# A change to a kernel

A Trainium2 kernel in raw Bass. Each change is traced through the code before it is run; then its result is given, and at the end why.

## The inputs

From the reference program:

~~~python
D_MODEL = 1024
BATCH = 1
SEQ = 512
DEPTH = 2
CTX_LEN = 256
GRID_W = 64
MIX_W = D_MODEL
N_GROUPS = 4
GROUP_W = MIX_W // N_GROUPS
IN_W = 8 * GROUP_W
NA_HEADS = 4
NA_HEAD_DIM = GROUP_W // NA_HEADS
NA_ROWS = 8
NA_COLS = 16
CONV_K = 3
FOURIER_HEADS = 4
FOURIER_DIM = GROUP_W // FOURIER_HEADS
S5_CH = 16
S5_GROUPS = GROUP_W // S5_CH
S5_STATE = 64
PEER_HEADS = 8
PEER_KEYS = 128
PEER_EXPERTS = PEER_KEYS * PEER_KEYS
PEER_TOPK = 16
PEER_QDIM = 256
PEER_HALF = PEER_QDIM // 2
PEER_CHUNK = 128
N_MOD = 6
EPS = 1e-6
NEG = -1e30
kernel_name = "hybrid_natten_conv_fnet_s5_peer_dit"
_drawn_inputs = setup_inputs
def setup_inputs(seed: int = 0) -> dict:
    key = jax.random.key(seed)
    ks = iter(jax.random.split(key, 40))
    f32 = jnp.float32
    def nrm(shape, s):
        return jax.random.normal(next(ks), shape, f32) * s
    D = D_MODEL
    n_idx = jnp.arange(S5_STATE, dtype=f32)
    return {
        "x": nrm((BATCH, SEQ, D), 1.0),
        "c": nrm((BATCH, D), 1.0),
        "ctx": nrm((BATCH, CTX_LEN, D), 1.0),
        "c_ctx": nrm((D,), 1.0),
        "ada_w": nrm((DEPTH, D, N_MOD * D), 0.5 * D ** -0.5),
        "ada_b": nrm((DEPTH, N_MOD * D), 0.02),
        "norm1_g": 1.0 + nrm((DEPTH, D), 0.02),
        "norm2_g": 1.0 + nrm((DEPTH, D), 0.02),
        "w_in": nrm((DEPTH, D, IN_W), D ** -0.5),
        "na_rpb": nrm((DEPTH, NA_HEADS, 2 * NA_ROWS - 1, 2 * NA_COLS - 1), 0.02),
        "conv_w": nrm((DEPTH, CONV_K, GROUP_W), CONV_K ** -0.5),
        "s5_a_re": -0.5 + nrm((DEPTH, 2, S5_GROUPS, S5_STATE), 0.01),
        "s5_a_im": math.pi * n_idx + nrm((DEPTH, 2, S5_GROUPS, S5_STATE), 0.01),
        "s5_b_re": nrm((DEPTH, 2, S5_GROUPS, S5_STATE, S5_CH), (2.0 * S5_CH) ** -0.5),
        "s5_b_im": nrm((DEPTH, 2, S5_GROUPS, S5_STATE, S5_CH), (2.0 * S5_CH) ** -0.5),
        "s5_c_re": nrm((DEPTH, 2, S5_GROUPS, S5_CH, S5_STATE), (2.0 * S5_STATE) ** -0.5),
        "s5_c_im": nrm((DEPTH, 2, S5_GROUPS, S5_CH, S5_STATE), (2.0 * S5_STATE) ** -0.5),
        "s5_log_dt": jax.random.uniform(next(ks), (DEPTH, 2, S5_GROUPS), f32,
                                        minval=math.log(1e-3), maxval=math.log(1e-1)),
        "s5_d": nrm((DEPTH, GROUP_W), 1.0),
        "s5_w_glu": nrm((DEPTH, GROUP_W, GROUP_W), GROUP_W ** -0.5),
        "grp_g": 1.0 + nrm((DEPTH, N_GROUPS, GROUP_W), 0.02),
        "w_out": nrm((DEPTH, MIX_W, D), MIX_W ** -0.5),
        "peer_wq": nrm((DEPTH, D, PEER_HEADS * PEER_QDIM), D ** -0.5),
        "peer_keys": nrm((DEPTH, PEER_HEADS, 2, PEER_KEYS, PEER_HALF), PEER_HALF ** -0.5),
        "peer_u": nrm((DEPTH, PEER_EXPERTS, D), D ** -0.5),
        "peer_v": nrm((DEPTH, PEER_EXPERTS, D), 1.0),
        "final_g": 1.0 + nrm((D,), 0.02),
    }
def setup_inputs(seed=0):
    import zlib
    import numpy as np
    out = dict(_drawn_inputs(seed))
    spreads = {}
    factors = {}
    for name, (base, spread) in spreads.items():
        noise = np.random.default_rng([zlib.crc32(name.encode()), seed]).standard_normal(out[name].shape)
        drawn = base * np.exp(spread * noise) if base else spread * noise
        out[name] = __import__('jax').numpy.asarray(drawn.astype(out[name].dtype))
    for name, factor in factors.items():
        out[name] = (out[name] * factor).astype(out[name].dtype)
    return out
~~~

## The kernel

This version passes the check below. Parts that the changes do not touch are left out, as marked.

~~~python
import math
from contextlib import ExitStack
import numpy as np
import concourse.bass as bass
from concourse import mybir
F32 = mybir.dt.float32
U32 = mybir.dt.uint32
ALU = mybir.AluOpType
ACT = mybir.ActivationFunctionType
AX = mybir.AxisListType
P = 128
D = 1024
KC = D // P
SEQ, CTX = 512, 256
TOK = SEQ + CTX
NT, NTL = TOK // P, SEQ // P
DEPTH = 2
N_MOD = 6
GW = 256
NH, DH = 4, 64
GRID_W, ROWS = 64, SEQ // 64
BASE = 64
NS = 10
UNITS = 16
# ... lines 25 to 29 left out
SH1, SC1, G1, SH2, SC2, G2 = range(N_MOD)
class Signal:
    def __init__(self, sem):
        self.sem, self.n = sem, 0
    def on(self, ins, by=1):
        ins.then_inc(self.sem, by)
        self.n += by
        return self.n
def done(eng, signal, ins):
    eng.wait_ge(signal.sem, signal.on(ins))
class Machine:
    def __init__(self, nc, ctx):
# ... lines 42 to 52 stand in the diff
        self.ring = ctx.enter_context(nc.sbuf_tensor("ring", [P, RING * 2 * D], F32))
        self.seeds = ctx.enter_context(nc.sbuf_tensor("s5_seeds", [P, NS, 3, UNITS], F32))
        self.tmp = ctx.enter_context(nc.sbuf_tensor("s5_tmp", [P, 16, UNITS], F32))
        self.big = ctx.enter_context(nc.sbuf_tensor("big", [P, HALVES * TOK], F32))
        self.bank = [ctx.enter_context(nc.psum_tensor(f"bank{i}", [P, 512], F32)) for i in range(8)]
# ... lines 58 to 61 left out
class Stage:
    def __init__(self, m, last=False):
        self.m, self.nc, self.stack, self.last = m, m.nc, ExitStack(), last
        m.stages += 1
    def __enter__(self):
        return self
    def __exit__(self, *e):
        return self.stack.__exit__(*e)
    def sem(self, name):
        sem = self.stack.enter_context(self.nc.semaphore(name))
        self.m.spent.append(sem.num)
        return Signal(sem)
    def sb(self, name, shape, dtype=F32):
        return self.stack.enter_context(self.nc.sbuf_tensor(f"{name}_{self.m.stages}", shape, dtype))
    def block(self):
        return self.stack.enter_context(self.nc.Block(no_gpsimd_drain=not self.last))
def bcast(ap, shape):
    return ap.broadcast_to(shape)
def stage_clear(m):
    with m.nc.Block(no_gpsimd_drain=True) as block:
        @block.gpsimd
# ... lines 83 to 132 stand in the diff
                    sp.dma_start(ring[:, j, :, :], w[:, :, bass.ds((i + 1) * (W * 512) + 512 * j, 512)]) \
# ... lines 134 to 139 stand in the diff
                    pe.wait_ge(ev.sem, b - 3)
                for k in range(KC):
# ... lines 142 to 184 stand in the diff
            for c in range(2):
                act.wait_ge(self.turned.sem, 2 * i + c + 1)
                bank = m.bank[self.banks[(2 * i + c) % len(self.banks)]]
                self.copied.on(m.nc.scalar.activation(self.ht[:, 4 * c:4 * c + 4, t * P:(t + 1) * P],
# ... lines 189 to 195 stand in the diff
        for t in self.tiles:
            st = t // NTL
            done(dve, self.scaled, V.scalar_tensor_tensor(out=m.h[:, t, :], in0=m.x[:, t, :], scalar=ssq[:, t:t + 1],
                                                          in1=self.rows[:, st, self.sc, :], op0=ALU.mult, op1=ALU.mult))
            self.h_done.on(V.tensor_tensor(m.h[:, t, :], m.h[:, t, :], self.rows[:, st, self.sh, :], ALU.add))
        dve.wait_ge(self.h_done.sem, n)
    def tensor(self, pe):
        m, banks = self.m, self.banks
        for i, t in enumerate(self.tiles):
            pe.wait_ge(self.h_done.sem, i + 1)
            for c in range(2):
                u = 2 * i + c
                if u >= len(banks):
                    pe.wait_ge(self.copied.sem, u - len(banks) + 1)
# ... lines 210 to 213 left out
        pe.wait_ge(self.copied.sem, 2 * len(self.tiles))
class Project:
    def __init__(self, s, m, w_view, groups, ht, places, banks):
        self.m, self.w, self.groups, self.ht, self.places, self.banks = m, w_view, groups, ht, places, banks
        self.loaded = [s.sem(f"w_loaded{j}") for j in range(len(places))]
        self.used, self.multiplied, self.copied = s.sem("w_used"), s.sem("product_done"), s.sem("product_copied")
        self.u_pe = self.u_act = 0
    def outs(self, g):
        _col, dst, feat, spans = self.groups[g]
# ... lines 223 to 225 left out
    def sync(self, sp):
        W = len(self.places)
# ... lines 228 to 231 left out
    def tensor_group(self, pe, g):
        nc, W, NB = self.m.nc, len(self.places), len(self.banks)
        w = self.places[g % W]
        pe.wait_ge(self.loaded[g % W].sem, 16 * (g // W + 1))
        for _dst, b, t0, n in self.outs(g):
            if self.u_pe >= NB:
                pe.wait_ge(self.copied.sem, self.u_pe - NB + 1)
# ... lines 239 to 248 left out
        for dst, _b, _t0, n in self.outs(g):
# ... lines 250 to 253 left out
def stage_inputs(m, a, l, rows, groups, w_view, ht, seeds, tmp, wide, lc, base):
    nc = m.nc
    with Stage(m) as s:
        norm = Norm(s, m, rows, SC1, SH1, ht, list(range(NT)), (0, 1, 2, 3))
# ... lines 258 to 260 left out
        block = s.block()
        @block.sync
# ... lines 263 to 268 stand in the diff
            for g in range(len(groups)):
                proj.scalar_group(act, g)
        @block.vector
        def _(dve):
            norm.vector(dve)
            s5.vector(dve)
        @block.tensor
        def _(pe):
            norm.tensor(pe)
# ... lines 278 to 284 stand in the diff
        bias = s.sb("pos_bias", [P, NH, 16, GRID_W])
        falling = ht[:, 0:6, :].rearrange("p k t -> p (k t)")[:, 0:NH * 16 * GRID_W] \
            .rearrange("p (h j c) -> p h j c", h=NH, j=16)
        flip = s.sb("flip", [P, P])
        mask = s.sb("col_mask", [P, GRID_W])
        sc = s.sb("scores", [P, SCORE_BUFS, TOK])
        pt = s.sb("probs_T", [P, 2, TOK])
        st = s.sb("softmax_stats", [P, 4, 4])
        loads, biased, turned = s.sem("bias_loaded"), s.sem("bias_masked"), s.sem("bias_turned")
# ... lines 294 to 299 stand in the diff
        pad, rows = 2 * GRID_W - 1, 17
        block = s.block()
        scaled = [sum(1 + (t < NTL) for t, _h in todo[:i + 1]) for i in range(N)]
# ... lines 303 to 305 left out
        def _(sp):
            loads.on(sp.dma_start(mask[:, :], a["col_mask"]), 16)
            loads.on(sp.dma_start(flip[:, :], a["flip"]), 16)
            for h in range(NH):
                for half in range(2):
                    src = bass.AP(tensor=a["rpb"].tensor,
# ... lines 312 to 317 stand in the diff
                dve.wait_ge(loads.sem, loads.n)
                for b in range(2 * NH):
                    h, j = b // 2, 8 * (b % 2)
                    dve.wait_ge(turned.sem, b + 1)
# ... lines 322 to 324 left out
                dve.wait_ge(biased.sem, 2 * NH)
            def finish(i):
                t, h = todo[i]
                dve.wait_ge(ex.sem, i + 1)
                rc.on(nc.vector.reciprocal(st[:, i % 4, 2:3], st[:, i % 4, 1:2]))
                dve.wait_ge(om.sem, i + 1)
# ... lines 331 to 333 left out
            for i, (t, h) in enumerate(todo):
# ... lines 335 to 337 left out
                if i >= SCORE_BUFS:
                    dve.wait_ge(tp.sem, i - SCORE_BUFS + 1)
# ... lines 340 to 378 left out
        def _(pe):
# ... lines 380 to 398 left out
            def transpose(i):
                t, _h = todo[i]
                pe.wait_ge(ex.sem, i + 1)
                if i >= 1:
                    pe.wait_ge(pc.sem, 2 * i - 1)
                for n in range(0 if t < NTL else NTL, NT):
                    dst = turned_bank(i, n // NTL)[:, (n % NTL) * P:(n % NTL + 1) * P]
                    last = nc.tensor.transpose(dst, sc[:, i % SCORE_BUFS, n * P:(n + 1) * P], m.ident[:, :])
                tp.on(last)
# ... lines 408 to 421 left out
            for i in range(N):
# ... lines 423 to 427 left out
                if i == n_ctx - 2:
                    pe.wait_ge(pc.sem, 2 * (i + 1))
                    turn_bias()
# ... lines 431 to 445 stand in the diff
        @block.vector
        def _(dve):
            for n in range(2):
                ch.on(nc.vector.memset(z[:, n, :], 0.0))
            dve.wait_ge(ch.sem, ch.n)
            dve.wait_ge(loads.sem, 16)
            for f in range(2):
                for st, t0, n in spans:
                    z0 = t0 + 1 + 2 * st
                    t = slice(t0, t0 + n)
                    done(dve, ch, nc.vector.tensor_tensor(z[:, f, z0:z0 + n], cc[:, f, t], cx[:, f, t], ALU.mult))
                    done(dve, ch, nc.vector.tensor_scalar(cx[:, f, t], z[:, f, z0 - 1:z0 - 1 + n], w[:, f, 0:1], None, ALU.mult))
                    for j in (1, 2):
                        done(dve, ch, nc.vector.scalar_tensor_tensor(out=cx[:, f, t], in0=z[:, f, z0 - 1 + j:z0 - 1 + j + n],
                                                                     scalar=w[:, f, j:j + 1], in1=cx[:, f, t],
                                                                     op0=ALU.mult, op1=ALU.add))
# ... lines 462 to 496 stand in the diff
                for lt in range(n // P):
                    last = nc.tensor.matmul(m.bank[i % 4][:, :n], fz[:, t0 // P + lt, f * P:(f + 1) * P],
                                            tab[st][:, lt, c, :], start=(lt == 0), stop=(lt == n // P - 1))
                mm.on(last)
            pe.wait_ge(cp.sem, len(first))
            for i, t in enumerate(tiles):
                if i >= 4:
                    pe.wait_ge(oc.sem, i - 3)
# ... lines 505 to 512 stand in the diff
                act.wait_ge(mm.sem, i + 1)
                cp.on(nc.scalar.activation(pf[:, f, c, t0:t0 + n], m.bank[i % 4][:, :n], ACT.Copy))
# ... lines 515 to 520 stand in the diff
class S5Weights:
    def __init__(self, s, m, a, l, seeds, tmp, wide, lc, base):
        self.m, self.a, self.l = m, a, l
        self.seeds, self.tmp, self.wide, self.lc, self.base = seeds, tmp, wide, lc, base
        self.pr = s.sb("s5_params", [P, 3, UNITS])
        self.bw = s.sb("s5_b", [P, 2, UNITS, 16])
        self.cw = s.sb("s5_c", [P, 2, UNITS, 16])
        self.bb = s.sb("s5_b_bar", [P, 3, UNITS, 16])
        self.bt = s.sb("base_tmp", [P, 2, UNITS, BASE // 2])
        self.loads, self.chain, self.placed = s.sem("s5_loaded"), s.sem("s5_chain"), s.sem("s5_placed")
# ... lines 531 to 535 left out
    def vector(self, dve):
        V = self.m.nc.vector
        ch, wd, loads, K = self.chain, self.placed, self.loads, 10
# ... lines 539 to 580 left out
        for _ in range(K):
# ... lines 582 to 635 left out
        while n < BASE:
            c0, s0 = base[:, 0, :, 0:n], base[:, 1, :, 0:n]
            E = [bcast(seeds[:, j, q, :].unsqueeze(2), [P, UNITS, n]) for q in range(2)]
            t0, t1 = bt[:, 0, :, 0:n], bt[:, 1, :, 0:n]
# ... lines 640 to 644 left out
def stage_s5(m, a, l, u, y, tiles, seeds, radius, wide, lc, base, ht):
    nc = m.nc
    order = [d * 8 + 4 * f + j for f in range(2) for d in range(2) for j in range(4)]
    with Stage(m) as s:
        tab = ht[:, 0:4, :].rearrange("p (a c) t -> p a c t", a=2)
        bu = ht[:, 4:8, :].rearrange("p (a c) t -> p a c t", a=2)
        wr, g_, pr = (m.part(i, "q t", q=q, t=TOK) for i, q in ((0, 2), (2 * TOK, 2), (4 * TOK, 4)))
        yf = m.part(8 * TOK, "f t", f=2, t=TOK)
        gl, sg = (m.part(10 * TOK + i * 2 * GW, "f n", f=2, n=GW) for i in (0, 1))
# ... lines 654 to 659 stand in the diff
        sk, ge, gm, gt, si, go = (s.sem(n) for n in ("skip_added", "gelu_done", "glu_mm", "gelu_T", "sigmoid_done",
                                                     "glu_done"))
        drive = [[m.bank[3 * i + j] for j in range(3)] for i in range(2)]
        read_lat, read_ctx = m.bank[6], m.bank[7]
        block = s.block()
        @block.sync
        def _(sp):
            loads.on(sp.dma_start(dsk[:, :], a["s5_d"][l]), 16)
            loads.on(sp.dma_start(gl, a["s5_w_glu"][l].rearrange("(f p) n -> p f n", p=P)), 16)
        @block.gpsimd
        def _(pool):
            G = nc.gpsimd
            for i, un in enumerate(order):
# ... lines 673 to 678 left out
                while n < TOK:
                    w = min(n, TOK - n)
                    E = [seeds[:, j, q, un:un + 1] for q in range(3)]
                    for out, a0, e0, a1, e1 in ((c, c, 0, sn, 2), (sn, c, 1, sn, 0)):
                        tch.on(G.tensor_scalar(tt_[:, 0, :w], a0[:, 0:w], E[e0], 1.0, ALU.mult, ALU.mult))
                        done(pool, tch, G.tensor_scalar(tt_[:, 1, :w], a1[:, 0:w], E[e1], 1.0, ALU.mult, ALU.mult))
                        last = G.tensor_tensor(out[:, n:n + w], tt_[:, 0, :w], tt_[:, 1, :w], ALU.add)
# ... lines 686 to 690 left out
        def _(pe):
# ... lines 692 to 736 left out
            pe.wait_ge(loads.sem, loads.n)
            for i, t in enumerate(tiles):
                if i >= 2:
                    pe.wait_ge(go.sem, i - 1)
# ... lines 741 to 749 left out
        def _(act):
            for k in range(2):
                act.wait_ge(tp.sem, k + 1)
                lbc.on(act.activation(lb[:, 4 * k:4 * k + 4, :], m.bank[k][:, :].rearrange("p (b n) -> p b n", b=4), ACT.Copy))
            for i in range(UNITS):
                act.wait_ge(bm.sem, i + 1)
                if i >= 2:
                    act.wait_ge(ch.sem, 8 * (i - 2) + 4)
                for c in range(2):
# ... lines 759 to 764 stand in the diff
                ge.on(nc.scalar.activation(pr[:, f, :], yf[:, f, :], ACT.Gelu_apprx_tanh))
            for i, t in enumerate(tiles):
                act.wait_ge(gm.sem, i + 1)
                if i >= 2:
                    act.wait_ge(go.sem, i - 1)
                si.on(nc.scalar.activation(sg[:, i % 2, :], m.bank[i % 2][:, 0:GW], ACT.Sigmoid))
        @block.vector
        def _(dve):
            V = nc.vector
            dve.wait_ge(loads.sem, loads.n)
            for i, un in enumerate(order):
# ... lines 776 to 791 left out
                dve.wait_ge(ch.sem, ch.n)
# ... lines 793 to 810 left out
def stage_merge(m, a, l, rows, y, yt, tiles):
    nc = m.nc
    n = len(tiles)
# ... lines 814 to 823 stand in the diff
        def _(sp):
            g_in.on(sp.dma_start(gg[:, :], a["grp_g"][l:l + 1, :].broadcast_to([P, D])), 16)
            w_in.on(sp.dma_start(w[:, :, :], a["w_out"][l].rearrange("(k p) n -> p k n", p=P)), 16)
# ... lines 827 to 835 stand in the diff
                for c in range(2):
                    act.wait_ge(tp.sem, 2 * i + c + 1)
# ... lines 838 to 847 stand in the diff
            dve.wait_ge(g_in.sem, 16)
            for t in tiles:
# ... lines 850 to 853 left out
            for i, t in enumerate(tiles):
                for c in range(2):
                    dve.wait_ge(mm.sem, 2 * i + c + 1)
                    cols = slice(512 * c, 512 * c + 512)
# ... lines 858 to 861 left out
        def _(pe):
            for i, t in enumerate(tiles):
                pe.wait_ge(yn.sem, 4 * (i + 1))
                for c in range(2):
                    u = 2 * i + c
                    if u >= 4:
                        pe.wait_ge(ev.sem, u - 3)
# ... lines 869 to 873 left out
            for i, t in enumerate(tiles):
                pe.wait_ge(ev.sem, 2 * (i + 1))
# ... lines 876 to 885 left out
def stage_peer(m, a, l, rows, ht, w_view, tiles):
    nc = m.nc
    uv = a[f"peer_uv{l}"]
    with Stage(m) as s:
# ... lines 890 to 896 stand in the diff
                       (4, 5, 6, 7))
        keys = s.sb("keys_T", [P, HALVES, PK])
# ... lines 899 to 913 left out
        junk = s.sb("dot_products", [P, 2, D], mybir.dt.bfloat16)
        dot, act_ = s.sb("dots", [P, 2, 2]), s.sb("gelu_dots", [P, 2, 2])
        diag = s.sb("diag_w", [P, 2, 2, P])
        hcur = s.sb("h_cur", [P, D])
        k_in = s.sem("keys_loaded")
        gathered, before = m.gathered, m.gathered[0].n
# ... lines 920 to 926 stand in the diff
        block = s.block()
        class chain:
            def __init__(self, dve):
                self.dve, self.n = dve, 0
                dve.sem_clear(ch.sem)
            def __call__(self, ins):
                ins.then_inc(ch.sem, 1)
                self.n += 1
                self.dve.wait_ge(ch.sem, self.n)
        def topk_half(dve, t, h, z):
            c = chain(dve)
            if z == 0:
                dve.wait_ge(sc.sem, t * PH + (h + 1))
                dve.sem_inc(begun.sem, 1)
# ... lines 941 to 1005 left out
        def vector_tile(dve, t, stream, with_next):
# ... lines 1007 to 1032 left out
                    gates_norm(dve, t + 1)
                if with_next and p == 4 * PH + 8:
                    publish(dve, 0)
# ... lines 1036 to 1041 stand in the diff
                c(V.tensor_tensor(prod[:, cols], acc[j][:, :], m.gate2[:, stream, cols], ALU.mult))
            acc_free.on(V.tensor_tensor(xt, xt, prod[:, :], ALU.add))
        def stage_scores_act(act, t, h):
            act.wait_ge(tk.sem, t * PH + (h + 1))
            qc.on(nc.scalar.activation(qs[:, h % 2, :, :], qt[:, 2 * h:2 * h + 2, bass.ds(t * P, P)], ACT.Copy))
        def scalar_tile(act, t, with_next):
            for p in range(PAIRS):
                if with_next and p % 4 == 0 and p < 4 * PH:
                    stage_scores_act(act, t + 1, p // 4)
                act.wait_ge(dots.sem, t * PAIRS + (p + 2))
# ... lines 1052 to 1057 stand in the diff
        def scores(pe, t, h):
            pe.wait_ge(qc.sem, t * PH + (h + 1))
# ... lines 1060 to 1063 left out
        def tensor_tile(pe, t, with_next):
            for p in range(PAIRS):
# ... lines 1066 to 1068 left out
                if p == 0:
                    pe.wait_ge(acc_free.sem, t + 1)
# ... lines 1071 to 1076 left out
        turn = min(n - 1, NTL)
# ... lines 1078 to 1083 left out
        def _(sp):
            sp.dma_start(keys[:, :, :], a["peer_keys"][l]).then_inc(k_in.sem, 16)
            proj.sync(sp)
        @block.gpsimd
        def _(pool):
            every_tile(pool, lambda t, st, nxt: pool_tile(pool, t))
            for g in gathered:
                g.n += n * 16 * SLOTS // RING
        @block.vector
        def _(dve):
            norm.vector(dve)
            dve.sem_inc(tk.sem, 2)
            dve.sem_inc(dots.sem, 1)
            dve.sem_inc(acc_free.sem, 1)
            for part in range(4 * PH):
                topk_part(dve, 0, part)
            gates_shift(dve, 0)
            gates_norm(dve, 0)
            publish(dve, 0)
            every_tile(dve, lambda t, st, nxt: vector_tile(dve, t, st, nxt))
        @block.scalar
        def _(act):
            norm.scalar(act)
            for h in range(PH):
                proj.scalar_group(act, h)
# ... lines 1109 to 1114 stand in the diff
            norm.tensor(pe)
            for h in range(PH):
                proj.tensor_group(pe, h)
                if h == 0:
                    pe.wait_ge(k_in.sem, 16)
                scores(pe, 0, h)
            pe.sem_inc(used.sem, PRIME)
            every_tile(pe, lambda t, st, nxt: tensor_tile(pe, t, nxt))
# ... lines 1123 to 1131 stand in the diff
            sp.dma_start(fg[:, :], a["final_g"].broadcast_to([P, D])).then_inc(g_in.sem, 16)
            for t in range(NTL):
                sp.wait_ge(fo.sem, t + 1)
                sp.dma_start(out[t * P:(t + 1) * P, :], m.h[:, t, :]).then_inc(st.sem, 16)
# ... lines 1136 to 1148 stand in the diff
            dve.wait_ge(g_in.sem, 16)
            for t in range(NTL):
                fo.on(nc.vector.scalar_tensor_tensor(out=m.h[:, t, :], in0=m.x[:, t, :], scalar=ssq[:, t:t + 1],
                                                     in1=fg[:, :], op0=ALU.mult, op1=ALU.mult))
def build(nc, a, out, until=None):
    count = [0]
    def go(stage, *args):
        count[0] += 1
        if until is None or count[0] <= until:
# ... lines 1158 to 1164 stand in the diff
            tiles = every if l < DEPTH - 1 else every[:NTL]
            out_spans = spans[:2 if l < DEPTH - 1 else 1]
            view = lambda w: w[l].rearrange("(k p) n -> p k n", p=P)
            ht = m.ring[:, 0:KC * TOK].rearrange("p (k t) -> p k t", k=KC)
            rows = m.ring[:, KC * TOK:].rearrange("p (s j d) -> p s j d", s=2, j=N_MOD - 1)
# ... lines 1170 to 1173 left out
            q, k, cb, cc, cx, su = (m.part(i * 2 * TOK, "f t", f=2, t=TOK) for i in (0, 1, 2, 3, 4, 7))
            v, fz = (m.part(i * 2 * TOK, "t n", t=NT, n=GW) for i in (5, 6))
            go(stage_inputs, m, a, l, rows,
               [(7, su, True, spans), (0, q, True, out_spans), (1, k, True, spans), (2, v, False, every),
# ... lines 1178 to 1186 stand in the diff
            if l < DEPTH - 1:
                go(stage_clear, m)
        if until is None:
            stage_final(m, a, out)
def constants():
# ... lines 1192 to 1202 left out
    chan = np.zeros((P, 2, P), np.float32)
    c, sn = dft(DH, 1.0)
# ... lines 1205 to 1217 stand in the diff
    }
def layouts(x, c, ctx, c_ctx, ada_w, ada_b, norm1_g, norm2_g, w_in, na_rpb, conv_w, s5_a_re, s5_a_im, s5_b_re,
# ... lines 1220 to 1254 left out
~~~

## The check

Each version is built for the chip and then run in the instruction-level simulator with its race detector on. The run must end, and the outputs must be finite and agree with the reference within bounds. A version can fail by a data race, a semaphore race, a deadlock, NaN or inf, wrong values, a read of memory that it has not written, or a refusal by the build. The simulator fills memory that was never written with NaN and refuses most reads of bytes that still belong to an earlier tile. The race detector takes semaphore waits and drains, with what follows from them, as order. Queue order serves between TensorE's matmuls and transposes, except in the row-tile case below; on another engine it does not order a compute instruction's write after an earlier compute instruction's read, whatever the distance. It also counts as data races, when nothing orders them, two engines on one PSUM bank and 32-partition quadrant, reads included; two matmuls from different row tiles of one tiling mode into one bank and quadrant; and two Pool instructions in which different Q7 cores both read or both write the same 16 partitions, the cores being counted from each operand's start partition. A wait on an engine's compute instruction covers its earlier compute instructions. Most reads of SBUF or PSUM bytes last written under another tensor's name are refused, padding included.

## Change 1, to the kernel above

~~~diff
--- before.py
+++ after.py
@@ -42,11 +42,14 @@
         self.nc = nc
         self.stages = 0
         self.gathered = [Signal(ctx.enter_context(nc.semaphore(f"gathered{j}"))) for j in range(RING)]
+        self.rows_in = Signal(ctx.enter_context(nc.semaphore("rows_loaded")))
+        self.mod = [nc.dram_tensor(f"mod_rows{l}", (2, N_MOD * D), F32).ap() for l in range(DEPTH)]
         self.spent = []
         self.x = ctx.enter_context(nc.sbuf_tensor("x_stream", [P, NT, D], F32))
         self.ident = ctx.enter_context(nc.sbuf_tensor("ident", [P, P], F32))
         self.cond = ctx.enter_context(nc.sbuf_tensor("cond_silu", [P, KC, 2], F32))
-        self.pick = ctx.enter_context(nc.sbuf_tensor("pick_stream", [2, 2, P], F32))
+        self.ssq = ctx.enter_context(nc.sbuf_tensor("x_squares", [P, NT], F32))
+        self.gsq = ctx.enter_context(nc.sbuf_tensor("group_squares", [P, NT, 4], F32))
         self.iota = ctx.enter_context(nc.sbuf_tensor("iota16", [P, TOPK], F32))
         self.gate2 = ctx.enter_context(nc.sbuf_tensor("gate2_rows", [P, 2, D], F32))
         self.h = ctx.enter_context(nc.sbuf_tensor("h_tok", [P, NT, D], F32))
@@ -83,50 +86,42 @@
         def _(pool):
             pool.sem_clear(range(min(m.spent), max(m.spent) + 1))
     m.spent.clear()
-def stage_load(m, a):
-    nc = m.nc
-    with Stage(m) as s:
-        loads, c_in, c_out = s.sem("loads_done"), s.sem("cond_loaded"), s.sem("silu_done")
-        raw = s.sb("cond_raw", [P, KC, 2])
-        block = s.block()
-        @block.sync
-        def _(sp):
-            c_in.on(sp.dma_start(raw[:, :, :], a["cond"]), 16)
-            loads.on(sp.dma_start(m.x[:, :NTL, :], a["x"].rearrange("(t p) d -> p t d", p=P)), 16)
-            loads.on(sp.dma_start(m.x[:, NTL:, :], a["ctx"].rearrange("(t p) d -> p t d", p=P)), 16)
-            loads.on(sp.dma_start(m.ident[:, :], a["ident"]), 16)
-            loads.on(sp.dma_start(m.pick[:, :, :], a["pick"]), 16)
-            loads.on(sp.dma_start(m.iota[:, :], a["iota"]), 16)
-            sp.wait_ge(loads.sem, loads.n)
-        @block.scalar
-        def _(act):
-            act.wait_ge(c_in.sem, 16)
-            c_out.on(nc.scalar.activation(m.cond[:, :, :], raw[:, :, :], ACT.Silu))
 def stage_modulation(m, a, l, rows, ht):
     nc = m.nc
     NB = N_MOD * D // 512
     W = 3
+    PER = D // 512
     with Stage(m) as s:
         ring = m.part(0, "w k n", w=W, k=KC, n=512)
         mod = s.sb("mod", [2, N_MOD, D])
+        raw, junk = s.sb("cond_raw", [P, KC, 2]), s.sb("squares", [P, D])
         bias = m.h[0:2, :, :]
         gains = ht[0:2, 0:4, :].rearrange("a k t -> a (k t)")[:, 0:2 * D].rearrange("a (g d) -> a g d", g=2)
         w_in = [s.sem(f"ada_w_loaded{j}") for j in range(W)]
-        small = s.sem("bias_loaded")
-        mm, ev, chain, bc, cp = (s.sem(n) for n in ("mod_mm", "mod_evac", "mod_rows", "row_mm", "row_copied"))
+        small, c_in, c_out, x_in, sq = (s.sem(n) for n in ("bias_loaded", "cond_loaded", "silu_done", "x_loaded",
+                                                           "squares_done"))
+        mm, ev, vec, wr = (s.sem(n) for n in ("mod_mm", "mod_evac", "vector_done", "mod_written"))
         w = a["ada_w"][l].rearrange("(k p) n -> p k n", p=P)
         modv = mod[:, :, :].rearrange("a j d -> a (j d)")
         biasv = bias[:, :, :].rearrange("a j d -> a (j d)")
-        rowv = rows[:, :, :, :].rearrange("p s j d -> p s (j d)")
         block = s.block()
         @block.sync
         def _(sp):
-            for r in range(2):
-                small.on(sp.dma_start(bias[r:r + 1, :, :].rearrange("a j d -> a (j d)"), a["ada_b"][l:l + 1, :]), 16)
-                small.on(sp.dma_start(gains[r:r + 1, 0, :], a["norm1_g"][l:l + 1, :]), 16)
-                small.on(sp.dma_start(gains[r:r + 1, 1, :], a["norm2_g"][l:l + 1, :]), 16)
+            if l == 0:
+                c_in.on(sp.dma_start(raw[:, :, :], a["cond"]), 16)
             for j in range(W):
                 sp.dma_start(ring[:, j, :, :], w[:, :, 512 * j:512 * (j + 1)]).then_inc(w_in[j].sem, 16)
+                if j == 0:
+                    for r in range(2):
+                        small.on(sp.dma_start(bias[r:r + 1, :, :].rearrange("a j d -> a (j d)"),
+                                              a["ada_b"][l:l + 1, :]), 16)
+                        small.on(sp.dma_start(gains[r:r + 1, 0, :], a["norm1_g"][l:l + 1, :]), 16)
+                        small.on(sp.dma_start(gains[r:r + 1, 1, :], a["norm2_g"][l:l + 1, :]), 16)
+            if l == 0:
+                x_in.on(sp.dma_start(m.x[:, :NTL, :], a["x"].rearrange("(t p) d -> p t d", p=P)), 16)
+                x_in.on(sp.dma_start(m.x[:, NTL:, :], a["ctx"].rearrange("(t p) d -> p t d", p=P)), 16)
+                x_in.on(sp.dma_start(m.ident[:, :], a["ident"]), 16)
+                x_in.on(sp.dma_start(m.iota[:, :], a["iota"]), 16)
             with sp.Fori(0, NB // W - 1) as i:
                 for j in range(W):
                     sp.wait_ge(mm.sem, i * W + (j + 1))
@@ -134,6 +129,8 @@
                       .then_inc(w_in[j].sem, 16)
         @block.tensor
         def _(pe):
+            if l == 0:
+                pe.wait_ge(c_out.sem, 1)
             for b in range(NB):
                 pe.wait_ge(w_in[b % W].sem, 16 * (b // W + 1))
                 if b >= 4:
@@ -142,43 +139,48 @@
                     last = nc.tensor.matmul(m.bank[b % 4][0:2, :], m.cond[:, k, :], ring[:, b % W, k, :],
                                             start=(k == 0), stop=(k == KC - 1))
                 mm.on(last)
-            pe.wait_ge(chain.sem, 2)
-            for st in range(2):
-                for b in range(NB):
-                    n = st * NB + b
-                    if n >= 4:
-                        pe.wait_ge(cp.sem, n - 3)
-                    bc.on(nc.tensor.matmul(m.bank[4 + n % 4][:, :], m.pick[:, st, :], modv[:, 512 * b:512 * b + 512],
-                                           start=True, stop=True))
         @block.vector
         def _(dve):
             dve.wait_ge(small.sem, small.n)
             for b in range(NB):
+                j = b // PER
                 dve.wait_ge(mm.sem, b + 1)
                 ev.on(nc.vector.tensor_tensor(modv[:, 512 * b:512 * b + 512], m.bank[b % 4][0:2, :],
                                               biasv[:, 512 * b:512 * b + 512], ALU.add))
-            dve.wait_ge(ev.sem, NB)
-            for j, g in ((SC1, 0), (SC2, 1)):
-                chain.on(nc.vector.scalar_tensor_tensor(out=mod[:, j, :], in0=mod[:, j, :], scalar=1.0,
-                                                        in1=gains[:, g, :], op0=ALU.add, op1=ALU.mult))
+                if b % PER == PER - 1:
+                    dve.wait_ge(ev.sem, b + 1)
+                    if j in (SC1, SC2):
+                        vec.on(nc.vector.scalar_tensor_tensor(out=mod[:, j, :], in0=mod[:, j, :], scalar=1.0,
+                                                              in1=gains[:, j // SC2, :], op0=ALU.add, op1=ALU.mult))
+                    else:
+                        vec.on(dve.nop())
         @block.scalar
         def _(act):
-            for n in range(2 * NB):
-                st, b = divmod(n, NB)
-                act.wait_ge(bc.sem, n + 1)
-                dst = rowv[:, st, 512 * b:512 * b + 512] if b < 10 else m.gate2[:, st, 512 * (b - 10):512 * (b - 9)]
-                cp.on(nc.scalar.activation(dst, m.bank[4 + n % 4][:, :], ACT.Copy))
+            if l == 0:
+                act.wait_ge(c_in.sem, 16)
+                c_out.on(nc.scalar.activation(m.cond[:, :, :], raw[:, :, :], ACT.Silu))
+                act.wait_ge(x_in.sem, x_in.n)
+                for t in range(NT):
+                    done(act, sq, nc.scalar.activation(junk[:, :], m.x[:, t, :], ACT.Square, accum_out=m.ssq[:, t:t + 1]))
+            for j in range(N_MOD):
+                act.wait_ge(vec.sem, j + 1)
+                cols = slice(j * D, (j + 1) * D)
+                wr.on(act.dma_start(m.mod[l][:, cols], mod[:, j, :]), 16)
+                act.wait_ge(wr.sem, wr.n)
+                for st in range(2):
+                    dst = rows[:, st, j, :] if j < G2 else m.gate2[:, st, :]
+                    m.rows_in.on(act.dma_start(dst, m.mod[l][st:st + 1, cols].broadcast_to([P, D])), 16)
+                if j == SC1:
+                    first_norm = m.rows_in.n
+            act.wait_ge(m.rows_in.sem, first_norm)
 class Norm:
-    def __init__(self, s, m, rows, sc, sh, ht, tiles, banks, junk=None):
+    def __init__(self, s, m, rows, sc, sh, ht, tiles, banks):
         self.m, self.rows, self.sc, self.sh, self.ht, self.tiles, self.banks = m, rows, sc, sh, ht, tiles, banks
-        self.junk, self.ssq = junk or s.sb("squares", [P, D]), s.sb("ssq", [P, NT])
-        self.squared, self.mean, self.root, self.h_done, self.turned, self.copied, self.scaled = (
-            s.sem(n) for n in ("squares_done", "mean_done", "root_done", "h_done", "h_transposed", "hT_copied", "h_scaled"))
+        self.ssq = m.ssq
+        self.mean, self.root, self.h_done, self.turned, self.copied, self.scaled = (
+            s.sem(n) for n in ("mean_done", "root_done", "h_done", "h_transposed", "hT_copied", "h_scaled"))
     def scalar(self, act):
         m, n, ssq = self.m, len(self.tiles), self.ssq
-        for t in self.tiles:
-            done(act, self.squared, m.nc.scalar.activation(self.junk[:, :], m.x[:, t, :], ACT.Square,
-                                                           accum_out=ssq[:, t:t + 1]))
         act.wait_ge(self.mean.sem, 2)
         self.root.on(m.nc.scalar.activation(ssq[:, :n], ssq[:, :n], ACT.Sqrt))
         for i, t in enumerate(self.tiles):
@@ -189,7 +191,6 @@
                                                       bank[:, :].rearrange("p (k n) -> p k n", k=4), ACT.Copy))
     def vector(self, dve):
         m, n, ssq, V = self.m, len(self.tiles), self.ssq, self.m.nc.vector
-        dve.wait_ge(self.squared.sem, n)
         done(dve, self.mean, V.tensor_scalar(ssq[:, :n], ssq[:, :n], 1.0 / D, EPS, ALU.mult, ALU.add))
         self.mean.on(V.reciprocal(ssq[:, :n], ssq[:, :n]))
         dve.wait_ge(self.root.sem, 1)
@@ -263,6 +264,7 @@
         def _(sp):
             s5.sync(sp)
             proj.sync(sp)
+            sp.wait_ge(m.rows_in.sem, m.rows_in.n)
         @block.scalar
         def _(act):
             norm.scalar(act)
@@ -278,7 +280,7 @@
             for g in range(len(groups)):
                 proj.tensor_group(pe, g)
 SCORE_BUFS = 3
-def stage_attention(m, a, l, qt, kt, v, y, tiles, ht):
+def stage_attention(m, a, l, qt, kt, v, y, tiles, ht, tables):
     nc = m.nc
     scale = DH ** -0.5
     with Stage(m) as s:
@@ -294,6 +296,7 @@
         sm, tp, om = s.sem("scores_mm"), s.sem("probs_transposed"), s.sem("out_mm")
         sb_, mx, rc, od = s.sem("scores_biased"), s.sem("max_done"), s.sem("sum_inverted"), s.sem("out_done")
         ex, pc = s.sem("exp_done"), s.sem("probsT_copied")
+        tables_in = s.sem("dft_loaded")
         context = [(t, h) for t in tiles[NTL:] for h in range(NH)]
         todo = context + [(t, h) for t in tiles[:NTL] for h in range(NH)]
         n_ctx, N = len(context), len(todo)
@@ -312,6 +315,10 @@
                                   offset=((l * NH + h) * rows + 1 - half) * pad,
                                   ap=[[1, GRID_W], [pad, 16], [1, GRID_W]])
                     loads.on(sp.dma_start(falling[64 * half:64 * half + 64, h, :, :], src), 16)
+            sp.wait_ge(turned.sem, 2 * NH)
+            for name, dst in tables[:2 if n_ctx else 1] + tables[2:]:
+                tables_in.on(sp.dma_start(dst, a[name]), 16)
+            sp.wait_ge(tables_in.sem, tables_in.n)
         @block.vector
         def _(dve):
             def mask_bias():
@@ -431,15 +438,19 @@
             weighted(N - 1)
 def spans_of(tiles):
     return [(0, 0, SEQ)] + ([(1, SEQ, CTX)] if len(tiles) > NTL else [])
-def stage_conv(m, a, l, cb, cc, cx, y, tiles):
+def stage_conv_fourier(m, a, l, cb, cc, cx, fz, y, tiles, tables):
     nc = m.nc
     with Stage(m) as s:
         z = s.sb("conv_z", [P, 2, TOK + 4])
         w = s.sb("conv_w", [P, 2, 3])
+        pf = s.sb("dft_positions", [P, 2, 2, TOK])
+        tab, ch_ = [dst for _name, dst in tables[:2]], tables[2][1]
         loads, ch, fin = s.sem("conv_w_loaded"), s.sem("conv_chain"), s.sem("conv_done")
-        tp, cp = s.sem("conv_transposed"), s.sem("conv_copied")
+        tp, cv = s.sem("conv_transposed"), s.sem("conv_copied")
+        mm, cp, om, oc = (s.sem(n) for n in ("pos_mm", "pos_copied", "chan_mm", "four_copied"))
         spans = spans_of(tiles)
         block = s.block()
+        first = [(st, t0, n, f, c) for st, t0, n in spans for f in range(2) for c in range(2)]
         @block.sync
         def _(sp):
             loads.on(sp.dma_start(w[:, :, :], a["conv_w"][l]), 16)
@@ -462,35 +473,6 @@
                     fin.on(nc.vector.tensor_tensor(cx[:, f, t], cx[:, f, t], cb[:, f, t], ALU.mult))
         @block.tensor
         def _(pe):
-            pe.wait_ge(fin.sem, 2 * len(spans))
-            for i, t in enumerate(tiles):
-                for f in range(2):
-                    last = nc.tensor.transpose(m.bank[i][:, f * P:(f + 1) * P], cx[:, f, t * P:(t + 1) * P], m.ident[:, :])
-                tp.on(last)
-        @block.scalar
-        def _(act):
-            for i, t in enumerate(tiles):
-                act.wait_ge(tp.sem, i + 1)
-                cp.on(nc.scalar.activation(y[:, t, GW:2 * GW], m.bank[i][:, 0:GW], ACT.Copy))
-def stage_fourier(m, a, fz, y, tiles):
-    nc = m.nc
-    with Stage(m) as s:
-        tab = [s.sb("dft_lat", [P, NTL, 2, SEQ]), s.sb("dft_ctx", [P, NT - NTL, 2, CTX])]
-        ch = s.sb("dft_channels", [P, 2, P])
-        pf = s.sb("dft_positions", [P, 2, 2, TOK])
-        loads, mm, cp, om, oc = (s.sem(n) for n in ("dft_loaded", "pos_mm", "pos_copied", "chan_mm", "four_copied"))
-        spans = spans_of(tiles)
-        block = s.block()
-        first = [(st, t0, n, f, c) for st, t0, n in spans for f in range(2) for c in range(2)]
-        @block.sync
-        def _(sp):
-            loads.on(sp.dma_start(ch[:, :, :], a["dft_chan"]), 16)
-            loads.on(sp.dma_start(tab[0][:, :, :, :], a["dft_lat"]), 16)
-            if len(spans) > 1:
-                loads.on(sp.dma_start(tab[1][:, :, :, :], a["dft_ctx"]), 16)
-        @block.tensor
-        def _(pe):
-            pe.wait_ge(loads.sem, loads.n)
             for i, (st, t0, n, f, c) in enumerate(first):
                 if i >= 4:
                     pe.wait_ge(cp.sem, i - 3)
@@ -505,8 +487,15 @@
                 for f in range(2):
                     for c in range(2):
                         last = nc.tensor.matmul(m.bank[4 + i % 4][:, f * P:(f + 1) * P], pf[:, f, c, t * P:(t + 1) * P],
-                                                ch[:, c, :], start=(c == 0), stop=(c == 1))
+                                                ch_[:, c, :], start=(c == 0), stop=(c == 1))
                 om.on(last)
+            pe.wait_ge(fin.sem, 2 * len(spans))
+            for i, t in enumerate(tiles):
+                if i >= 4:
+                    pe.wait_ge(cv.sem, i - 3)
+                for f in range(2):
+                    last = nc.tensor.transpose(m.bank[i % 4][:, f * P:(f + 1) * P], cx[:, f, t * P:(t + 1) * P], m.ident[:, :])
+                tp.on(last)
         @block.scalar
         def _(act):
             for i, (st, t0, n, f, c) in enumerate(first):
@@ -515,6 +504,9 @@
             for i, t in enumerate(tiles):
                 act.wait_ge(om.sem, i + 1)
                 oc.on(nc.scalar.activation(y[:, t, 2 * GW:3 * GW], m.bank[4 + i % 4][:, 0:GW], ACT.Copy))
+            for i, t in enumerate(tiles):
+                act.wait_ge(tp.sem, i + 1)
+                cv.on(nc.scalar.activation(y[:, t, GW:2 * GW], m.bank[i % 4][:, 0:GW], ACT.Copy))
 def reversed_columns(ap3, f, n):
     v = ap3[:, f, n - 1:n]
     return bass.AP(tensor=v.tensor, offset=v.offset, ap=[v.ap[0], [-1, n]])
@@ -654,6 +646,8 @@
         lb = s.sb("s5_b_lhsT", [P, 8, P])
         dsk = s.sb("s5_d", [P, 2])
         tt_ = s.sb("table_tmp", [P, 2, 256])
+        junk, sq = s.sb("group_squares_junk", [P, GW]), s.sem("group_squares")
+        finished = [(t, g) for t in tiles for g in range(3)]
         loads, tp, lbc, tb, bm, be, ch, pd, ym, tch = (s.sem(n) for n in (
             "s5w_loaded", "b_transposed", "b_copied", "table_done", "drive_mm", "drive_copied", "scan_chain",
             "products_done", "readout_done", "table_chain"))
@@ -759,6 +753,9 @@
                     act.activation(bu[:, i % 2, c, 0:CTX], drive[i % 2][2][:, c * CTX:(c + 1) * CTX], ACT.Copy)
                     last = act.activation(bu[:, i % 2, c, CTX:TOK], drive[i % 2][c][:, :], ACT.Copy)
                 be.on(last)
+                for t, g in finished[len(finished) * i // UNITS:len(finished) * (i + 1) // UNITS]:
+                    done(act, sq, nc.scalar.activation(junk[:, :], y[:, t, g * GW:(g + 1) * GW], ACT.Square,
+                                                       accum_out=m.gsq[:, t, g:g + 1]))
             act.wait_ge(ym.sem, UNITS)
             for f in range(2):
                 act.wait_ge(sk.sem, 2 * (f + 1))
@@ -814,10 +811,10 @@
     with Stage(m) as s:
         w = m.part(0, "k d", k=KC, d=D)
         gg = s.sb("group_gains", [P, D])
-        junk, ssq = s.sb("g_squares", [P, GW]), s.sb("g_ssq", [P, NT, 4])
+        junk, ssq = s.sb("squares", [P, D]), m.gsq
         prod = s.sb("gated", [P, D])
         w_in, g_in = s.sem("w_out_loaded"), s.sem("gains_loaded")
-        sq, ms, rt, yn, tp, ev, mm, add = (s.sem(x) for x in ("g_squares_done", "g_mean", "g_root", "y_normed",
+        sq, xsq, ms, rt, yn, tp, ev, mm, add = (s.sem(x) for x in ("g_squares_done", "x_squares_done", "g_mean", "g_root", "y_normed",
                                                               "y_transposed", "y_copied", "out_mm", "x_added"))
         block = s.block()
         @block.sync
@@ -827,9 +824,8 @@
         @block.scalar
         def _(act):
             for t in tiles:
-                for g in range(4):
-                    done(act, sq, nc.scalar.activation(junk[:, :], y[:, t, g * GW:(g + 1) * GW], ACT.Square,
-                                                       accum_out=ssq[:, t, g:g + 1]))
+                done(act, sq, nc.scalar.activation(junk[:, 0:GW], y[:, t, 3 * GW:4 * GW], ACT.Square,
+                                                   accum_out=ssq[:, t, 3:4]))
             act.wait_ge(ms.sem, 2)
             rt.on(nc.scalar.activation(ssq[:, :n, :], ssq[:, :n, :], ACT.Sqrt))
             for i, t in enumerate(tiles):
@@ -838,10 +834,13 @@
                     ev.on(nc.scalar.activation(yt[:, 4 * c:4 * c + 4, t * P:(t + 1) * P],
                                                m.bank[(2 * i + c) % 4][:, :].rearrange("p (k n) -> p k n", k=4),
                                                ACT.Copy))
+            for i, t in enumerate(tiles):
+                act.wait_ge(add.sem, 4 * (i + 1))
+                done(act, xsq, nc.scalar.activation(junk[:, :], m.x[:, t, :], ACT.Square, accum_out=m.ssq[:, t:t + 1]))
         @block.vector
         def _(dve):
             V = nc.vector
-            dve.wait_ge(sq.sem, 4 * n)
+            dve.wait_ge(sq.sem, n)
             done(dve, ms, V.tensor_scalar(ssq[:, :n, :], ssq[:, :n, :], 1.0 / GW, EPS, ALU.mult, ALU.add))
             ms.on(V.reciprocal(ssq[:, :n, :], ssq[:, :n, :]))
             dve.wait_ge(rt.sem, 1)
@@ -890,7 +889,7 @@
         ring = m.ring[:, :].rearrange("p (r d) -> p r d", r=RING)
         qt = m.part(0, "b t", b=HALVES, t=TOK)
         prod = s.sb("gated_experts", [P, D])
-        norm = Norm(s, m, rows, SC2, SH2, ht, tiles, (0, 1, 2, 3), junk=prod)
+        norm = Norm(s, m, rows, SC2, SH2, ht, tiles, (0, 1, 2, 3))
         spans = [(0, SEQ), (SEQ, CTX)][:1 if len(tiles) <= NTL else 2]
         proj = Project(s, m, w_view, [(h, qt[:, 2 * h:2 * h + 2, :], True, spans) for h in range(PH)], ht,
                        [rows[:, st, SH1:SC1 + 1, :].rearrange("p j (k n) -> p (j k) n", n=GW) for st in range(2)],
@@ -920,7 +919,7 @@
         ready, dots, gel, dg, used = (s.sem(x) for x in ("idx_ready", "dots_done", "gelu_done", "diag_done", "pair_used"))
         ch, issued, begun, acc_free = s.sem("topk_chain"), s.sem("pairs_begun"), s.sem("topk_begun"), s.sem("acc_free")
         qc, sc, tk = s.sem("q_staged"), s.sem("scores_done"), s.sem("scores_read")
-        ex, exi = s.sem("gates_exp"), s.sem("gates_shifted")
+        ex, exi, sq = s.sem("gates_exp"), s.sem("gates_shifted"), s.sem("x_squares_done")
         acc = [m.bank[0], m.bank[1]]
         n = len(tiles)
         V = nc.vector
@@ -1036,6 +1035,7 @@
             spread(PAIRS - 1)
             c = chain(dve)
             dve.wait_ge(used.sem, t * PAIRS + (PRIME + PAIRS))
+            dve.wait_ge(sq.sem, t + 1)
             xt = m.x[:, bass.ds(t, 1), :].rearrange("p a d -> p (a d)")
             for j in range(2):
                 cols = slice(512 * j, 512 * j + 512)
@@ -1052,6 +1052,9 @@
                 gel.on(nc.scalar.activation(act_[:, p % 2, :], dot[:, p % 2, :], ACT.Gelu_apprx_tanh))
                 if with_next and p == 4 * PH + 3:
                     exp_gates(act, t + 1)
+            act.wait_ge(acc_free.sem, t + 2)
+            sq.on(nc.scalar.activation(prod[:, :], m.x[:, bass.ds(t, 1), :].rearrange("p a d -> p (a d)"), ACT.Square,
+                                       accum_out=m.ssq[:, bass.ds(t, 1)]))
         def exp_gates(act, t):
             act.wait_ge(exi.sem, t + 1)
             ex.on(nc.scalar.activation(gate_next[:, :, :], gate_next[:, :, :], ACT.Exp))
@@ -1109,6 +1112,7 @@
                 act.wait_ge(proj.copied.sem, proj.u_act)
                 stage_scores_act(act, 0, h)
             exp_gates(act, 0)
+            act.sem_inc(sq.sem, 1)
             every_tile(act, lambda t, st, nxt: scalar_tile(act, t, nxt))
         @block.tensor
         def _(pe):
@@ -1123,9 +1127,8 @@
 def stage_final(m, a, out):
     nc = m.nc
     with Stage(m, last=True) as s:
-        fg, junk, ssq = s.sb("final_gain", [P, D]), s.sb("f_squares", [P, D]), s.sb("f_ssq", [P, NTL])
-        g_in, sq, ms, rt, fo, st = (s.sem(x) for x in ("final_gain_loaded", "f_squares_done", "f_mean", "f_root",
-                                                       "final_done", "stored"))
+        fg, ssq = s.sb("final_gain", [P, D]), m.ssq[:, 0:NTL]
+        g_in, ms, rt, fo, st = (s.sem(x) for x in ("final_gain_loaded", "f_mean", "f_root", "final_done", "stored"))
         block = s.block()
         @block.sync
         def _(sp):
@@ -1136,13 +1139,10 @@
             sp.wait_ge(st.sem, 16 * NTL)
         @block.scalar
         def _(act):
-            for t in range(NTL):
-                done(act, sq, nc.scalar.activation(junk[:, :], m.x[:, t, :], ACT.Square, accum_out=ssq[:, t:t + 1]))
             act.wait_ge(ms.sem, 2)
             rt.on(nc.scalar.activation(ssq[:, :], ssq[:, :], ACT.Sqrt))
         @block.vector
         def _(dve):
-            dve.wait_ge(sq.sem, NTL)
             done(dve, ms, nc.vector.tensor_scalar(ssq[:, :], ssq[:, :], 1.0 / D, EPS, ALU.mult, ALU.add))
             ms.on(nc.vector.reciprocal(ssq[:, :], ssq[:, :]))
             dve.wait_ge(rt.sem, 1)
@@ -1158,7 +1158,6 @@
             stage(*args)
     with ExitStack() as ctx:
         m = Machine(nc, ctx)
-        go(stage_load, m, a)
         every = list(range(NT))
         spans = [(0, SEQ), (SEQ, CTX)]
         for l in range(DEPTH):
@@ -1178,9 +1177,13 @@
                 (3, cb, True, out_spans), (4, cc, True, out_spans), (5, cx, True, out_spans),
                 (6, fz, False, tiles)], view(a["w_in"]), ht, m.seeds, m.tmp, wide, lc, base)
             y = m.h
-            go(stage_attention, m, a, l, q, k, v, y, tiles, ht)
-            go(stage_conv, m, a, l, cb, cc, cx, y, tiles)
-            go(stage_fourier, m, a, fz, y, tiles)
+            htf = ht.rearrange("p k t -> p (k t)")
+            end = NTL * 2 * SEQ
+            tables = [("dft_lat", htf[:, 0:end].rearrange("p (t c n) -> p t c n", t=NTL, c=2)),
+                      ("dft_ctx", htf[:, end:end + 4 * CTX].rearrange("p (t c n) -> p t c n", t=NT - NTL, c=2)),
+                      ("dft_chan", htf[:, end + 4 * CTX:end + 4 * CTX + 2 * P].rearrange("p (c n) -> p c n", c=2))]
+            go(stage_attention, m, a, l, q, k, v, y, tiles, ht, tables)
+            go(stage_conv_fourier, m, a, l, cb, cc, cx, fz, y, tiles, tables)
             go(stage_s5, m, a, l, su, y, tiles, m.seeds, m.tmp[:, 5, :], wide, lc, base, ht)
             go(stage_merge, m, a, l, rows, y, ht, tiles)
             go(stage_peer, m, a, l, rows, ht, view(a["peer_wq"]), tiles)
@@ -1205,13 +1208,11 @@
     for b in range(2):
         r = slice(b * DH, (b + 1) * DH)
         chan[r, 0, r], chan[r, 1, r] = c, -sn
-    pick = np.zeros((2, 2, P), np.float32)
-    pick[0, 0], pick[1, 1] = 1, 1
     turn = np.zeros((P, P), np.float32)
     for b in range(2):
         turn[b * GRID_W:(b + 1) * GRID_W, b * GRID_W:(b + 1) * GRID_W] = np.eye(GRID_W)[::-1]
     return {
-        "ident": np.eye(P, dtype=np.float32), "pick": pick, "flip": turn,
+        "ident": np.eye(P, dtype=np.float32), "flip": turn,
         "iota": np.tile(i.astype(np.float32), (P, 1)),
         "col_mask": np.concatenate([mask, mask]),
         "dft_lat": positions(SEQ), "dft_ctx": positions(CTX), "dft_chan": chan,
~~~

### Trace

1. Hunks in order.
 - `Machine` gains `rows_in` (one semaphore), `mod` (a DRAM tensor per layer), `ssq` and `gsq`; `pick` goes.
 - `stage_load` goes; its loads and Silu move into `stage_modulation` for `l == 0`.
 - `stage_modulation` drops the `pick` matmuls and banks 4-7; ACT stores `mod[:, j, :]` to DRAM and loads it back broadcast into `rows` or `gate2`, with the waits `vec`, `wr`, `rows_in`.
 - `Norm` drops its squares and uses `m.ssq`.
 - `stage_inputs`: sync waits for the full `rows_in`.
 - Attention: sync loads the DFT tables into `ht` after `turned`.
 - Conv and Fourier merge: banks 0-3, 4-7, then 0-3 again.
 - S5 takes squares of groups 0-2 into `gsq`; merge takes group 3 and squares of x (`xsq`).
 - Peer squares x per tile (`sq`, `prod` as junk); final reads `m.ssq`.
 - `build` and `constants` follow.

2. Initial loads. `pe.wait_ge(c_out.sem, 1)` precedes the first matmul on `m.cond`, and ACT waits `c_in` 16 before Silu. ACT waits `x_in.n`, which is 64 because the sync body is traced first; ident and iota are thus in before the block ends. `small.n` is 96, waited in full. Can this cycle? Sync's `Fori` needs `mm`, PE needs `c_out` and `ev`, and DVE needs `mm` and `small`; none of these needs ACT's square loop. No deadlock.

3. `vec`. For j=0, b=0 and 1: after b=1 DVE waits `ev` 2, then `dve.nop()` increments. The nop is sequencer-only, so is its increment too early? The wait on `ev` stands before it, so both adds have finished. For j=1 the increment is on the `scalar_tensor_tensor` itself. For j=2 the nop follows `ev` 6, an instruction later on DVE than that multiply, so count 3 cannot precede count 2. The gain index `j // SC2` gives 0 for j=1 and 1 for j=4. At j=5, `ev` 12 closes it. `vec` is ordered.

4. DRAM round trip. `wr.on(act.dma_start(m.mod[l][:, cols], mod[:, j, :]), 16)` is followed by `act.wait_ge(wr.sem, wr.n)`: 16, 32, ... 96. Only one `wr` DMA is ever in flight, so each wait is for exactly that store. The two broadcast loads then read DRAM that has landed.

5. `rows_in`. Values for layer 0: j=0 issues two loads, count 16 and 32; j=1 issues two, 48 and 64, and `first_norm` = 64. The loop goes on: j=2 issues 80 and 96, j=3 112 and 128, j=4 144 and 160, j=5 176 and 192. Only then comes `act.wait_ge(m.rows_in.sem, first_norm)`, a wait for 64. Does anything make the first four loads finish before the later eight may add to the semaphore? Between them ACT waits on `vec` (DVE work) and on `wr` (the store of another j). Neither depends on the broadcast loads of j=0 or j=1.
 Does the shared ACT queue order them? The Trainium skill's DMA page says completion is not FIFO per issuing engine, and that a wait for 16·(k+1) on a semaphore shared by DMAs in flight can pass before DMA k has landed, since later DMAs' increments fill the count. On the HWDGE path the increments come per SDMA engine, so 64 can be made up of, for example, most of the early loads' increments and some of those of a load of G1.

6. Consequence. The wait for 64 is a partial wait on a counter that up to twelve in-flight DMAs raise; different sets of increments can meet it. What follows it is the end of the block, then `stage_inputs`, where DVE reads `self.rows[:, st, self.sc, :]` and `self.rows[:, st, self.sh, :]`. The full wait there is on sync, `sp.wait_ge(m.rows_in.sem, m.rows_in.n)`, after `proj.sync(sp)`; DVE does not wait for it. So no other printed edge orders those reads after the loads of j=0 and 1. Whether the end of a Block waits for DMAs is in no printed line; even so, the wait itself stays ambiguous. Layer 1 repeats it: base 192, wait 256 of 384.
 The other partial-looking DMA waits keep one semaphore per slot (`w_in[j]`, `loaded[j]`) or wait for the total, so this one stands apart.

7. Later readers of `rows` and `gate2`: merge and peer come after the sync wait for 192, so the remaining eight loads are covered for them.

8. Attention tables. `falling` is 4096 elements of `ht`; tables reach 4096+1024+256 = 5376 of 6144. The load waits `turned` 8, the last PE reading of `falling`, and `tables_in.n` is waited in full. The call that raises `turned` is partly left out for layer 1.

9. Conv-Fourier. Position matmuls use banks 0-3 and `cp` is waited to `len(first)` before transposes reuse them. Channel matmuls use 4-7 with `oc`. Transposes of tile 4 wait `cv` 1. The chain is closed by `cv.sem, i - 3`.

10. S5 and merge. 18 pairs over 16 units: i=0 gives [0:1], i=7 gives [7:9], i=15 gives [16:18]; all covered. Merge computes g=3 and DVE waits `n`. `xsq` waits `add` 4(i+1); the lines that raise `add` are left out.

11. Peer. DVE's tile 0 waits `sq` 1, given by `act.sem_inc(sq.sem, 1)`; tile 1 waits 2, after the square of tile 0 has read x and written `prod`. ACT waits `acc_free` 2 for tile 0, which is the seed plus one add. No cycle arises, since DVE's final add needs nothing of ACT beyond the previous square. Final reads columns 0-3, written in layer 1.

12. Weighing. The fault of steps 5 and 6 is met in the first modulation stage: a wait for 64 among twelve unordered DMA completions. The detector is expected to flag the wait itself before the dependent reads of `rows` are judged, so a semaphore race ranks above a data race on `rows`. The remaining hunks close on the printed lines.

Verdict before the run: it fails with a semaphore race (chance of passing: 10 in 100).

### Result

The version failed with a semaphore race.

~~~text
SemaphoreRace: Activation (I-310) waits for semaphore $108 rows_loaded >= 64, which can be met by Activation (I-279) (incremented it to 16), Activation (I-280) (incremented it to 32), Activation (I-284) (incremented it to 48), Activation (I-285) (incremented it to 64) and also by Activation (I-299) (incremented it to 144), Activation (I-300) (incremented it to 160), Activation (I-304) (incremented it to 176), Activation (I-305) (incremented it to 192): on hardware the wait may pass after either.
~~~

## Trying a fix

Step 5 found this fault: `first_norm` = 64 counts I-279 to I-285 (16 to 64), while I-299 to I-305 (144 to 192) can supply the same count. The wait must stand at `j == SC1`, before any later load is issued.

~~~diff
--- before.py
+++ after.py
@@ -172,6 +172,5 @@
                     m.rows_in.on(act.dma_start(dst, m.mod[l][st:st + 1, cols].broadcast_to([P, D])), 16)
                 if j == SC1:
-                    first_norm = m.rows_in.n
-            act.wait_ge(m.rows_in.sem, first_norm)
+                    act.wait_ge(m.rows_in.sem, m.rows_in.n)
 class Norm:
     def __init__(self, s, m, rows, sc, sh, ht, tiles, banks):
~~~

At the moved wait only the four counted loads can raise `rows_in`: to 64 in layer 0, and from 192 to 256 in layer 1. Every later increment is ordered after the wait, and sync still waits for the total. No cycle arises, since none of those loads needs later ACT work. No space is added. What remains is a fault in later stages that the early stop hid, perhaps around left-out lines such as those raising `add`. Chance of passing: 80 in 100.

The patched version passed the check.

The run confirms in the simulator that the moved wait closes the race; the patched version was not run on a chip. It cures the fault, but gives up an overlap: stores and loads from `j` = 2 on now wait for the first four loads. "The wait must stand at `j == SC1`" is too strong: a semaphore of their own for those four would also do. The other hunks were not tested alone.

## Why change 1 failed

A wait for at least a count is safe against an increment it did not count when that increment is ordered after the wait, or after the increments it counted; here the later loads were ordered after neither. Before the change ACT copies out of PSUM wrote `rows`, so no transfer's completion was involved.

A chip could be harmed too: the Trainium skill's DMA page reports stale data on trn2 when transfers in flight share a semaphore. The printed code gives DVE in `stage_inputs` no wait of its own on `rows_in` before it reads `rows`; wrong values there are possible, but no run shows them.

The trace in hindsight. Step 5 decided it, and step 6 carried it to the DVE reads of `rows`, leaving open what the end of a Block does for transfers.

Step 11 is false in "DVE's final add needs nothing of ACT beyond the previous square". Before that add DVE also waits for `used`, which likely rests on ACT's Gelus through `gel` and `dg`, and, where a next tile is prepared, likely for `sc` in `topk_half`, which PE likely raises after ACT's `qc`. ACT issues that work before its wait on `acc_free`, so the conclusion that no cycle arises stands.

Steps 8 and 10 rested partly on left-out lines and said so. The result settles that the detector objects to the wait itself. The patched version, with the other hunks unchanged, supports the closings of steps 2 to 4 and 8 to 11 in the simulator only.

To carry over. When a change waits for part of a semaphore's total, list every increment of it that the wait does not count: one that is ordered neither after the wait nor after the increments it counts can meet the wait in their place. A wait placed before the later transfers are issued, a wait for the whole count in flight, or a semaphore for each group removes the doubt.
